# Transformer block with parallel attention, state-space mixer and gated feed-forward

A Trainium2 kernel in Tile, and a series of changes to it. Each change is traced through the code, then its result is given.

Weights stream through three `raw` slots, and `issue_split` turns each piece into an F32R `hi` and `lo` pair, three pieces ahead of use. TensorE multiplies each piece into one or four tiles of the five-slot `acc` PSUM tag, and every weight product is three matmuls over the split halves. Convolutions, attention heads, the state-space scan and the norms are Python generators: `spawn` runs a first step at once, and `advance`, called after every piece, admits later steps by the modelled clocks in `clk`. Unless `advance(True)` forces it, an urgent entry moves when it is ready or at every second advance; any other entry needs `ready_` and a backlog under `BEHIND`. Under `tc.manual_schedule()` the emitted order fixes each engine's queue, while slots and semaphores come from the pools and the tile framework.

## The inputs

The reference program's inputs, by name, type and shape:

~~~text
x: float32 [1, 512, 2048]
norm1_w: float32 [1, 2048]
w_in: float32 [1, 2048, 5648]
q_norm_w: float32 [1, 128]
k_norm_w: float32 [1, 128]
ssm_conv_w: float32 [1, 4, 1536]
ssm_conv_b: float32 [1, 1536]
dt_bias: float32 [1, 16]
a_log: float32 [1, 16]
d_skip: float32 [1, 16]
ssm_norm_w: float32 [1, 1024]
w_out: float32 [1, 2048, 2048]
norm2_w: float32 [1, 2048]
w_up: float32 [1, 2048, 11264]
ffn_conv_w: float32 [1, 3, 11264]
ffn_conv_b: float32 [1, 11264]
w_down: float32 [1, 5632, 2048]
~~~

## The kernel

This version passes the check below.

~~~python
import math
from contextlib import ExitStack
import concourse.bass as bass
import concourse.tile as tile
from concourse import mybir
from concourse._compat import with_exitstack
import concourse._compat as _compat
def _warn_once_fixed(msg, *args, **kwargs):
    kwargs.pop("level", None)
    pass
_compat.warn_once_per_call_stack = _warn_once_fixed
_compat.log.warn_once_per_call_stack = _warn_once_fixed
try:
    import concourse.bass as _b
    _b.log.warn_once_per_call_stack = _warn_once_fixed
except Exception:
    pass
F32 = mybir.dt.float32
F32R = mybir.dt.float32r
BF = mybir.dt.bfloat16
AF = mybir.ActivationFunctionType
OP = mybir.AluOpType
AX = mybir.AxisListType
D = 2048
S = 512
NK = D // 128
DH = 128
NH = 8
FF = 5632
NQ = 4
FT = FF // 128 // NQ
EPS = 1e-6
NEG = -1e30
_PC, _n = {}, 0
for _name, _w in (("nw1", 16), ("nw2", 16), ("sw", 8), ("qw", 1), ("kw", 1), ("dtb", 16),
                  ("alog", 16), ("dskip", 16), ("scw", 48), ("scb", 12)):
    _PC[_name] = _n
    _n += _w
NPC = _n
_PC["fcw"], _PC["fcb"], NPF = 0, 264, 352
def plan():
    L = []
    def fm(c0):
        L.extend(("fm", c0, h) for h in range(2))
    XB = 4096
    L.extend(("wide", XB, k) for k in range(0, NK, 2))
    fm(XB + 1024), fm(XB + 1280)
    L.extend(("z0", h, k) for h in range(2) for k in range(0, NK, 2))
    def pair(p):
        h = 2 * p
        fm(h * DH), fm(1024 + h * DH), fm(h * DH + DH)
        L.extend(("v", p, k) for k in range(0, NK, 4))
        fm(1024 + h * DH + DH)
    pair(0), pair(1)
    for i in range(4):
        fm(XB + 512 + i * 128)
    fm(XB + 1024 + 128), fm(XB + 1280 + 128)
    L.extend(("wide", 3072 + 512, k) for k in range(0, NK, 2))
    pair(2), pair(3)
    return L
OK_ORDER = list(range(8, 16)) + list(range(8))
def layout(x, norm1_w, w_in, q_norm_w, k_norm_w, ssm_conv_w, ssm_conv_b, dt_bias, a_log,
           d_skip, ssm_norm_w, w_out, norm2_w, w_up, ffn_conv_w, ffn_conv_b, w_down):
    import numpy as np
    c = np.ascontiguousarray
    xT = c(x[0].T.reshape(NK, 128, S))
    W = w_in[0].reshape(NK, 128, -1)
    def pack(blk):
        return blk.transpose(1, 0, 2).reshape(128, -1)
    wi, wz = [], []
    for kind, a, k in plan():
        if kind == "fm":
            wi.append(pack(W[k * 8:k * 8 + 8, :, a:a + 128]))
        elif kind == "wide":
            wi.append(pack(W[k:k + 2, :, a:a + 512]))
        elif kind == "v":
            wi.append(pack(W[k:k + 4, :, 2048 + a * 256:2048 + a * 256 + 256]))
        else:
            blk = W[k:k + 2]
            if a == 0:
                blk = np.concatenate([blk[:, :, 3072:3072 + 248], blk[:, :, 5632:5648]], axis=2)
            else:
                blk = blk[:, :, 3072 + 248:3072 + 512]
            wz.append(pack(blk))
    wi, wz = c(np.stack(wi)), c(np.stack(wz))
    Wo = w_out[0].reshape(NK, 128, D)
    wo = c(np.stack([pack(Wo[OK_ORDER[k:k + 2], :, :512]) for k in range(0, NK, 2)]
                    + [pack(Wo[OK_ORDER[k:k + 8], :, j * 128:j * 128 + 128])
                       for j in range(4, NK) for k in (0, 8)]))
    Wu = w_up[0].reshape(2, 8, 128, 2, FF // 128, 128)
    wu = c(Wu.transpose(4, 3, 0, 2, 1, 5).reshape(-1, 128, 1024))
    Wd = w_down[0].reshape(NQ, FT, 128, NK, 128)
    Wd = Wd.transpose(0, 3, 2, 1, 4)
    wda = c(Wd[:, :, :, :8].reshape(NQ * NK, 128, 1024))
    wdb = c(Wd[:, :, :, 8:].reshape(NQ * NK, 128, 384))
    pp = np.zeros((128, NPC), x.dtype)
    pf = np.zeros((128, NPF), x.dtype)
    def put(name, arr, pp=pp):
        pp[:, _PC[name]:_PC[name] + arr.shape[1]] = arr
    put("nw1", norm1_w[0].reshape(16, 128).T)
    put("nw2", norm2_w[0].reshape(16, 128).T)
    put("sw", ssm_norm_w[0].reshape(8, 128).T)
    put("qw", q_norm_w[0][:, None])
    put("kw", k_norm_w[0][:, None])
    for n, a in (("dtb", dt_bias), ("alog", a_log), ("dskip", d_skip)):
        put(n, np.broadcast_to(a[0][None], (128, 16)))
    put("scw", ssm_conv_w[0].reshape(4, 12, 128).transpose(2, 1, 0).reshape(128, 48))
    put("scb", ssm_conv_b[0].reshape(12, 128).T)
    put("fcw", ffn_conv_w[0].reshape(3, 88, 128).transpose(2, 1, 0).reshape(128, 264), pf)
    put("fcb", ffn_conv_b[0].reshape(88, 128).T, pf)
    return {"xT": xT, "wi": wi, "wz": wz, "wo": wo, "wu": wu, "wda": wda, "wdb": wdb, "pp": pp, "pf": pf}
class Paced:
    def __init__(self, eng, key, clk):
        self.eng, self.key, self.clk = eng, key, clk
    def cost(self, name, out, args):
        n = 1
        for d in out.shape[1:]:
            n *= d
        if self.key == "pe":
            if name == "transpose":
                return 0.11
            return (max(n * 1.7, 200) if args[0].dtype == F32 else max(n * 0.42, 55)) / 1000
        if self.key == "act":
            return 0.2 + 0.84 * n / 1000
        if self.key == "pool":
            return 0.5 + 0.17 * n
        if name in ("tensor_scalar", "tensor_copy"):
            return 0.08 + 0.6 * n / 1000
        if name == "reduce_max":
            n = 512
        return 0.08 + 1.05 * n / 1000
    def __getattr__(self, name):
        fn = getattr(self.eng, name)
        def call(out, *args, **kw):
            c = self.clk
            t = c[self.key]
            if c["last"][0] != self.key and self.key != "pe":
                t = max(t, c["last"][1])
            c[self.key] = t + self.cost(name, out, args)
            c["last"] = (self.key, c[self.key])
            return fn(out, *args, **kw)
        return call
@with_exitstack
def body(ctx, tc, xT, wi, wz, wo, wu, wda, wdb, pp, pf, outT, dbg={}):
    nc = tc.nc
    clk = {"pe": 0.0, "act": 0.0, "dve": 0.0, "pool": 0.0, "last": ("pe", 0.0)}
    V, A_, T, G = (Paced(e, k, clk) for e, k in
                   ((nc.vector, "dve"), (nc.scalar, "act"), (nc.tensor, "pe"), (nc.gpsimd, "pool")))
    consts = ctx.enter_context(tc.tile_pool(name="consts", bufs=1))
    wpool = ctx.enter_context(tc.tile_pool(name="w", bufs=3))
    psum = ctx.enter_context(tc.tile_pool(name="psum", bufs=4, space=bass.MemoryType.PSUM))
    dram = ctx.enter_context(tc.tile_pool(name="scratch", bufs=1, space=bass.MemoryType.DRAM))
    work = ExitStack()
    wk = work.enter_context(tc.tile_pool(name="work", bufs=1))
    ctx.enter_context(tc.manual_schedule())
    def acc_tile():
        return psum.tile([128, 512], F32, name="acc", bufs=5)
    def sm_tile():
        return psum.tile([128, 512], F32, name="sm", bufs=3)
    RW = 1024
    BEHIND = 3.0
    pieces = []
    raw_q = []
    state = {"dma": 0, "split": 0}
    def add_chunk(src, width, cuts, uses):
        ci = len(raw_q)
        raw_q.append((src, width))
        o = 0
        for w, u in zip(cuts, uses):
            pieces.append((ci, o, w, u))
            o += w
    raws, his, ready = {}, {}, {}
    def issue_dma(upto):
        while state["dma"] <= min(upto, len(raw_q) - 1):
            ci = state["dma"]
            src, width = raw_q[ci]
            r = wpool.tile([128, RW], F32, name="raw")
            nc.sync.dma_start(r[:, :width], src)
            raws[ci] = r
            state["dma"] += 1
    def issue_split(upto):
        while state["split"] <= min(upto, len(pieces) - 1):
            i = state["split"]
            ci, o, w, _ = pieces[i]
            issue_dma(ci)
            h = wpool.tile([128, 528], F32R, name="hi")
            l = wpool.tile([128, 528], F32R, name="lo")
            src = raws[ci][:, o:o + w]
            clk["last"] = ("pe", clk["pe"])
            A_.activation(h[:, :w], src, AF.Copy)
            V.tensor_tensor(l[:, :w], src, h[:, :w].bitcast(F32), op=OP.subtract)
            his[i] = (h, l)
            ready[i] = clk["dve"]
            state["split"] += 1
    def dump(n, ap):
        if n in dbg:
            nc.sync.dma_start(dbg[n], ap)
    A = [consts.tile([128, S], F32R, name=f"A{k}") for k in range(NK)]
    B = [consts.tile([128, S], F32R, name=f"B{k}") for k in range(NK)]
    C = [consts.tile([128, S], F32, name=f"C{k}") for k in range(NK)]
    par = consts.tile([128, NPC], F32, name="par")
    identf = consts.tile([128, 128], F32, name="identf")
    identb = consts.tile([128, 128], BF, name="identb")
    tri = consts.tile([128, 128], F32, name="tri")
    ones = consts.tile([128, 128], F32, name="ones")
    maskb = consts.tile([128, 256], BF, name="maskb")
    rbc = consts.tile([128, S], F32, name="rbc")
    rstd = consts.tile([128, 4], F32, name="rstd")
    epsms = consts.tile([128, 4], F32, name="epsms")
    nhalf = consts.tile([128, 8], F32, name="nhalf")
    ebase = consts.tile([128, 1], F32, name="ebase")
    ea_log = consts.tile([128, 16], F32, name="ea_log")
    def pc(name, i=0, n=1):
        o = _PC[name] + i
        return (p2["par"] if name[0] == "f" else par)[:, o:o + n]
    def make_consts():
        G.memset(nhalf, -0.5)
        G.memset(ebase, math.e)
        G.memset(ones, 1.0)
        G.memset(tri, 1.0)
        G.memset(identf, 1.0)
        G.affine_select(tri, tri, pattern=[[1, 128]], base=0, channel_multiplier=-1,
                        compare_op=OP.is_ge, fill=0.0)
        G.affine_select(identf, identf, pattern=[[1, 128]], base=0, channel_multiplier=-1,
                        compare_op=OP.is_equal, fill=0.0)
        V.tensor_copy(identb, identf)
        V.tensor_tensor(maskb[:, :128], tri, identf, op=OP.subtract)
        V.tensor_scalar(maskb[:, :128], maskb[:, :128], NEG, None, op0=OP.mult)
        V.memset(maskb[:, 128:], NEG)
    def stat_mm(ssq):
        p = sm_tile()
        for t in range(4):
            T.matmul(p[:, t:t + 1], ssq[:, t * 128:(t + 1) * 128], ones[:, 0:1], start=True, stop=True)
        V.tensor_scalar(rstd, p[:, 0:4], 1.0 / D, EPS, op0=OP.mult, op1=OP.add)
    def stat_bc():
        p = sm_tile()
        for t in range(4):
            T.transpose(p[:, t * 128:(t + 1) * 128], rstd[:, t:t + 1].to_broadcast([128, 128]), identf)
        A_.activation(rbc, p, AF.Copy)
    def g_norm1(ssq):
        yield
        stat_mm(ssq)
        V.tensor_scalar(epsms, rstd, EPS, None, op0=OP.mult)
        G.tensor_tensor(rstd, rstd, nhalf[:, 0:4], op=OP.pow)
        G.tensor_tensor(ea_log, ebase.to_broadcast([128, 16]), pc("alog", 0, 16), op=OP.pow)
        yield
        stat_bc()
        st["n1"] = True
    def tmp():
        return wk.tile([128, 516], F32, name="t", bufs=5)
    u_t = wk.tile([128, 516], F32, name="u")
    st = {}
    gens = []
    def spawn(g, urgent=False):
        step([g, 0.0, urgent, 0])
    def step(e):
        clk["last"] = ("pe", clk["pe"])
        old = clk["pe"], clk["act"], clk["dve"], clk["pool"]
        e[3] = 0
        try:
            say = next(e[0])
        except StopIteration:
            if e in gens:
                gens.remove(e)
            return
        if old != (clk["pe"], clk["act"], clk["dve"], clk["pool"]):
            e[1] = max(clk[k] for k in ("pe", "act", "dve", "pool") if k != "pool" or clk[k] != old[3]) + 0.3
        if e not in gens:
            e[2] = e[2] or say == "soon"
            gens.append(e)
        elif say == "soon":
            e[2] = True
        elif say == "later":
            e[2] = False
    def advance(force=False):
        for e in list(gens):
            e[3] += 1
            ready_ = clk["pe"] >= e[1]
            if force or (e[2] and (ready_ or e[3] > 1)) or \
                    (ready_ and max(clk["act"], clk["dve"]) < clk["pe"] + BEHIND):
                step(e)
    locks = set()
    def lock(n):
        while n in locks:
            yield
        locks.add(n)
    def ssm_group(g):
        return dict(xs=wk.tile([128, 4, 512], F32, name="xs"),
                    Bf=wk.tile([128, S], F32, name="Bf"), Bt=wk.tile([128, 4, 128], F32, name="Bt"),
                    Cf=wk.tile([128, S], F32, name="Cf"), sz=wk.tile([128, 4, 512], F32, name="sz"))
    def g_conv(acc, ci, sg, kind, fi):
        V.tensor_tensor(u_t[:, 3:515], acc, rbc, op=OP.mult)
        t = tmp()
        A_.activation(t[:, :S], u_t[:, 3:515], AF.Identity, bias=pc("scb", ci), scale=pc("scw", ci * 4 + 3))
        for j in range(3):
            V.scalar_tensor_tensor(t[:, :S], u_t[:, j:j + S], pc("scw", ci * 4 + j), t[:, :S],
                                   op0=OP.mult, op1=OP.add)
        yield
        if kind == "xs":
            s = tmp()[:, :S]
        else:
            s = sg[kind]
        A_.activation(s, t[:, :S], AF.Silu)
        yield
        yield
        if kind == "Cf":
            return
        p = sm_tile()
        for c in range(4):
            T.transpose(p[:, c * 128:(c + 1) * 128], s[:, c * 128:(c + 1) * 128], identf)
        dst = sg["xs"][:, :, fi * 128:(fi + 1) * 128] if kind == "xs" else sg["Bt"]
        A_.activation(dst, p.rearrange("p (c f) -> p c f", c=4), AF.Copy)
    dtr = wk.tile([128, 4, 16], F32, name="dtr")
    loga = wk.tile([128, 4, 16], F32, name="loga")
    def g_dt():
        yield
        f = lambda x: x.rearrange("p a b -> p (a b)")
        d = f(dtr)
        xde = wk.tile([128, 512], F32, name="xde")
        na, e, s, s2, q = (xde[:, i * 64:(i + 1) * 64] for i in range(5))
        V.scalar_tensor_tensor(na, d, -1.0, d, op0=OP.mult, op1=OP.min)
        G.tensor_tensor(e, ebase.to_broadcast([128, 64]), na, op=OP.pow)
        for _ in range(4):
            yield
        V.tensor_scalar(s, e, 2.0, None, op0=OP.add)
        V.reciprocal(s, s)
        V.tensor_tensor(s, e, s, op=OP.mult)
        V.tensor_tensor(s2, s, s, op=OP.mult)
        V.tensor_scalar(q, s2, 1.0 / 17, None, op0=OP.mult)
        for n in (15, 13, 11, 9, 7, 5, 3):
            V.scalar_tensor_tensor(q, q, 1.0 / n, s2, op0=OP.add, op1=OP.mult)
        V.scalar_tensor_tensor(q, q, 1.0, s, op0=OP.add, op1=OP.mult)
        V.tensor_scalar(d, d, 0.0, None, op0=OP.max)
        V.scalar_tensor_tensor(d, q, 2.0, d, op0=OP.mult, op1=OP.add)
        V.scalar_tensor_tensor(loga, dtr, -1.0, ea_log[:, None, :].to_broadcast([128, 4, 16]),
                               op0=OP.mult, op1=OP.mult)
        st["dt"] = True
    def g_ssm(g, sg):
        while "dt" not in st or "sz%d" % g not in st:
            yield
        hs = slice(g * 8, g * 8 + 8)
        acs = wk.tile([128, 4, 8], F32, name="acs")
        ex = wk.tile([128, 3, 4, 8], F32, name="ex")
        la = wk.tile([128, 4, 8], F32, name="la")
        V.tensor_copy(la, loga[:, :, hs])
        yield
        p = sm_tile()
        for i, m in enumerate((tri, ones)):
            T.matmul(p[:, i * 32:(i + 1) * 32], m, la.rearrange("p a b -> p (a b)"), start=True, stop=True)
        fl = lambda i: ex[:, i].rearrange("p a b -> p (a b)")
        V.tensor_copy(acs.rearrange("p a b -> p (a b)"), p[:, :32])
        V.tensor_copy(fl(2), p[:, 32:64])
        V.tensor_copy(fl(0), p[:, :32])
        V.tensor_tensor(fl(1), fl(2), fl(0), op=OP.subtract)
        A_.activation(ex, ex, AF.Exp)
        h = wk.tile([128, 512], F32, name="h")
        yield
        pr = sm_tile()
        T.transpose(pr[:32, :128], acs.rearrange("p a b -> p (a b)"), identf)
        row = wk.tile([32, 128], F32, name="row")
        V.tensor_copy(row, pr[:32, :128])
        drow = dram.tile([4, 8, 128], F32, name="drow%d" % g)
        nc.sync.dma_start(drow.rearrange("a b c -> (a b) c"), row)
        pb = sm_tile()
        for c in range(4):
            cs = slice(c * 128, (c + 1) * 128)
            T.matmul(pb[:, cs], sg["Bf"][:, cs], sg["Cf"][:, cs], start=True, stop=True)
        cbm = sg["Bf"].rearrange("p (a b) -> p a b", a=4)
        V.tensor_tensor(cbm, pb.rearrange("p (a b) -> p a b", a=4), tri[:, None, :].to_broadcast([128, 4, 128]),
                        op=OP.mult)
        bc = lambda x: x[:, :, None].to_broadcast([128, 8, 64])
        hv = lambda x: x.rearrange("p (a b) -> p a b", a=8)
        for c in range(4):
            cs = slice(c * 128, (c + 1) * 128)
            E = [wk.tile([128, 4, 128], F32, name="E", bufs=2) for _ in range(2)]
            for i in range(2):
                nc.sync.dma_start(E[i], drow[c:c + 1, 4 * i:4 * i + 4, :].to_broadcast([128, 4, 128]))
            yield
            yield
            for hh in range(8):
                V.tensor_scalar(E[hh // 4][:, hh % 4, :], E[hh // 4][:, hh % 4, :],
                                acs[:, c, hh:hh + 1], 0.0, op0=OP.subtract, op1=OP.min)
            for i in range(2):
                A_.activation(E[i], E[i], AF.Exp)
            yield
            xdt = wk.tile([128, 512], F32, name="xdt")
            xde = wk.tile([128, 512], F32, name="xde")
            V.tensor_tensor(hv(xdt), hv(sg["xs"][:, c, :]), bc(dtr[:, c, hs]), op=OP.mult)
            for i in range(2):
                V.tensor_tensor(E[i], E[i], cbm[:, c:c + 1, :].to_broadcast([128, 4, 128]), op=OP.mult)
            if c < 3:
                V.tensor_tensor(hv(xde), hv(xdt), bc(ex[:, 1, c, :]), op=OP.mult)
            yield
            yield
            pd = sm_tile()
            for hh in range(8):
                T.matmul(pd[:, hh * 64:(hh + 1) * 64], E[hh // 4][:, hh % 4, :],
                         xdt[:, hh * 64:(hh + 1) * 64], start=True, stop=True)
            y = wk.tile([128, 512], F32, name="y")
            V.tensor_tensor(hv(y), hv(sg["xs"][:, c, :]), bc(pc("dskip", g * 8, 8)), op=OP.mult)
            V.tensor_tensor(y, y, pd, op=OP.add)
            if c > 0:
                po = sm_tile()
                T.matmul(po, sg["Cf"][:, cs], h, start=True, stop=True)
                t = tmp()[:, :S]
                V.tensor_tensor(hv(t), hv(po), bc(ex[:, 0, c, :]), op=OP.mult)
                V.tensor_tensor(y, y, t, op=OP.add)
            if c < 3:
                ps = sm_tile()
                T.matmul(ps, sg["Bt"][:, c, :], xde, start=True, stop=True)
                if c == 0:
                    A_.activation(h, ps, AF.Copy)
                else:
                    V.tensor_tensor(hv(h), hv(h), bc(ex[:, 2, c, :]), op=OP.mult)
                    V.tensor_tensor(h, h, ps, op=OP.add)
            yield
            V.tensor_tensor(y, y, sg["sz"][:, c, :], op=OP.mult)
            t = tmp()[:, :S]
            ss = wk.tile([128, 1], F32, name="ss", bufs=2)
            A_.activation(t, y, AF.Square, accum_out=ss)
            V.tensor_scalar(ss, ss, 1.0 / 512, EPS, op0=OP.mult, op1=OP.add)
            G.tensor_tensor(ss, ss, nhalf[:, 0:1], op=OP.pow)
            V.tensor_scalar(y, y, ss, None, op0=OP.mult)
            yield
            yield
            pt = sm_tile()
            for f in range(4):
                T.transpose(pt[:, f * 128:(f + 1) * 128], y[:, f * 128:(f + 1) * 128], identf)
            for f in range(4):
                i = g * 4 + f
                A_.activation(C[8 + i][:, cs], pt[:, f * 128:(f + 1) * 128], AF.Copy, scale=pc("sw", i))
        st["ssm%d" % g] = True
    def g_q(acc, hd):
        qh = wk.tile([128, S], F32R, name="qh", bufs=2)
        ql = wk.tile([128, S], F32R, name="ql", bufs=2)
        A_.activation(qh, acc, AF.Copy, scale=pc("qw"))
        V.scalar_tensor_tensor(ql, acc, pc("qw"), qh.bitcast(F32), op0=OP.mult, op1=OP.subtract)
        sq = tmp()[:, :S]
        A_.activation(sq, acc, AF.Square)
        hd["q"] = (qh, ql)
        yield "soon"
        scq = wk.tile([128, 4], F32, name="scq", bufs=3)
        p = sm_tile()
        for t in range(4):
            T.matmul(p[:, t:t + 1], sq[:, t * 128:(t + 1) * 128], ones[:, 0:1], start=True, stop=True)
        V.scalar_tensor_tensor(scq, p[:, 0:4], 1.0 / DH, epsms, op0=OP.mult, op1=OP.add)
        G.tensor_tensor(scq, scq, nhalf[:, 0:4], op=OP.pow)
        V.tensor_scalar(scq, scq, DH ** -0.5, None, op0=OP.mult)
        hd["scq"] = scq
    def g_head(acc, hd):
        kt = wk.tile([128, S], F32, name="kt")
        A_.activation(kt, acc, AF.Copy, scale=pc("kw"))
        sq = tmp()[:, :S]
        A_.activation(sq, acc, AF.Square)
        yield "soon"
        rk = wk.tile([128, 4], F32, name="rk", bufs=2)
        p = sm_tile()
        for t in range(4):
            T.matmul(p[:, t:t + 1], sq[:, t * 128:(t + 1) * 128], ones[:, 0:1], start=True, stop=True)
        V.scalar_tensor_tensor(rk, p[:, 0:4], 1.0 / DH, epsms, op0=OP.mult, op1=OP.add)
        G.tensor_tensor(rk, rk, nhalf[:, 0:4], op=OP.pow)
        yield "later"
        yield from lock("kh")
        p = sm_tile()
        for t in range(4):
            T.transpose(p[:, t * 128:(t + 1) * 128], rk[:, t:t + 1].to_broadcast([128, 128]), identf)
        kh = wk.tile([128, S], F32R, name="kh")
        kl = wk.tile([128, S], F32R, name="kl")
        V.tensor_tensor(kt, kt, p, op=OP.mult)
        A_.activation(kh, kt, AF.Copy)
        V.tensor_tensor(kl, kt, kh.bitcast(F32), op=OP.subtract)
        qh, ql = hd["q"]
        for half in range(2):
            yield
            w = 256 * (half + 1)
            nb_ = half + 1
            Pt = [wk.tile([128, 512], F32, name="P", bufs=2) for _ in range(nb_)]
            def pv(i):
                return Pt[i][:, :w] if half else Pt[0][:, i * 256:(i + 1) * 256]
            ps = [sm_tile() for _ in range(nb_)]
            def sv(i):
                return ps[i][:, :w] if half else ps[0][:, i * 256:(i + 1) * 256]
            mx = wk.tile([128, 2], F32, name="mx", bufs=2)
            sm = wk.tile([128, 2], F32, name="sum", bufs=2)
            nb = wk.tile([128, 2], F32, name="nb", bufs=2)
            for i in range(2):
                qs = slice((2 * half + i) * 128, (2 * half + i + 1) * 128)
                T.matmul(sv(i), qh[:, qs], kh[:, :w], start=True, stop=False)
                T.matmul(sv(i), qh[:, qs], kl[:, :w], start=False, stop=False)
                T.matmul(sv(i), ql[:, qs], kh[:, :w], start=False, stop=False)
                o = w - 256 + 128 * i
                T.matmul(sv(i)[:, o:], identb, maskb[:, :w - o], start=False, stop=True)
                if half:
                    V.reduce_max(mx[:, i:i + 1], sv(i), axis=AX.X)
            if not half:
                V.reduce_max(mx, ps[0].rearrange("p (a b) -> p a b", a=2), axis=AX.X)
            V.scalar_tensor_tensor(nb, mx, -1.0, hd["scq"][:, 2 * half:2 * half + 2], op0=OP.mult, op1=OP.mult)
            for i in range(2):
                t = 2 * half + i
                A_.activation(pv(i), sv(i), AF.Exp, bias=nb[:, i:i + 1], scale=hd["scq"][:, t:t + 1],
                              accum_out=sm[:, i:i + 1])
            V.reciprocal(sm, sm)
            for i in range(2):
                V.tensor_scalar(pv(i), pv(i), sm[:, i:i + 1], None, op0=OP.mult)
            if half:
                locks.discard("kh")
            yield
            yield from lock("PT")
            ph = wk.tile([128, 4, 256], F32R, name="PTh")
            pl = wk.tile([128, 4, 256], F32R, name="PTl")
            for b2 in range(nb_):
                p = sm_tile()
                for b in range(2):
                    for i in range(2):
                        T.transpose(p[:, b * 256 + i * 128:b * 256 + (i + 1) * 128],
                                    pv(i)[:, (2 * b2 + b) * 128:(2 * b2 + b + 1) * 128], identf)
                hv = ph[:, 2 * b2:2 * b2 + 2, :].rearrange("p a b -> p (a b)")
                A_.activation(hv, p, AF.Copy)
                V.tensor_tensor(pl[:, 2 * b2:2 * b2 + 2, :].rearrange("p a b -> p (a b)"), p,
                                hv.bitcast(F32), op=OP.subtract)
            yield
            while "v" not in hd["pair"]:
                yield
            vh, vl = hd["pair"]["v"]
            po = sm_tile()
            hc = slice((hd["i"] % 2) * 128, (hd["i"] % 2) * 128 + 128)
            nkb = 2 * nb_
            for b in range(nkb):
                T.matmul(po[:, :256], vh[:, b, hc], ph[:, b, :], start=b == 0, stop=False)
                T.matmul(po[:, :256], vh[:, b, hc], pl[:, b, :], start=False, stop=False)
                T.matmul(po[:, :256], vl[:, b, hc], ph[:, b, :], start=False, stop=b == nkb - 1)
            locks.discard("PT")
            A_.activation(C[hd["i"]][:, half * 256:(half + 1) * 256], po[:, :256], AF.Copy)
        st["head%d" % hd["i"]] = True
    def mm3(out, ah, al, bh, bl, first, last):
        T.matmul(out, ah, bh, start=first, stop=False)
        T.matmul(out, ah, bl, start=False, stop=False)
        T.matmul(out, al, bh, start=False, stop=last)
    def fm_uses(R, k0, nks, nk_tot, box, done):
        uses = []
        for nk in nks:
            def use(h, l, k0=k0, nk=nk):
                if k0 == 0:
                    box["acc"] = acc_tile()
                for kk in range(nk):
                    k = k0 + kk
                    rh, rl = R(k)
                    mm3(box["acc"], h[:, kk * 128:(kk + 1) * 128], l[:, kk * 128:(kk + 1) * 128], rh, rl,
                        k == 0, k == nk_tot - 1)
                if k0 + nk == nk_tot:
                    done(box["acc"])
            uses.append(use)
            k0 += nk
        return uses
    def wide_use(R, k, box, done, pre=None):
        def use(h, l):
            if pre is not None:
                pre(k)
            if k == 0:
                box["acc"] = [acc_tile() for _ in range(4)]
            rh, rl = R(k)
            for t in range(4):
                ts_ = slice(t * 128, (t + 1) * 128)
                mm3(box["acc"][t], h[:, ts_], l[:, ts_], rh, rl, k == 0, k == NK - 1)
                if k == NK - 1:
                    done(t, box["acc"][t])
        return use
    def tok_use(k0, nk, cols, box, done):
        def use(h, l):
            if k0 == 0:
                box["acc"] = [acc_tile() for _ in range(4)]
            edge = k0 == 0 or k0 + nk == NK
            order = [(kk, t) for t in range(4) for kk in range(nk)] if edge else \
                    [(kk, t) for kk in range(nk) for t in range(4)]
            for kk, t in order:
                k = k0 + kk
                ts_ = slice(t * 128, (t + 1) * 128)
                cc = slice(kk * cols, (kk + 1) * cols)
                o = box["acc"][t][:, :cols]
                T.matmul(o, A[k][:, ts_], h[:, cc], start=k == 0, stop=False)
                T.matmul(o, A[k][:, ts_], l[:, cc], start=False, stop=False)
                T.matmul(o, B[k][:, ts_], h[:, cc], start=False, stop=k == NK - 1)
                if k == NK - 1:
                    done(t, box["acc"][t])
        return use
    XR = lambda k: (A[k], B[k])
    ssq_box = {}
    def load_x(k):
        t = tmp()[:, :S]
        nc.sync.dma_start(t, xT[k])
        ssq_box[k] = t
    def prep_x(k):
        t = ssq_box.pop(k)
        A_.activation(A[k], t, AF.Copy, scale=pc("nw1", k))
        V.scalar_tensor_tensor(B[k], t, pc("nw1", k), A[k].bitcast(F32), op0=OP.mult, op1=OP.subtract)
        if k == 0:
            ssq_box["s"] = wk.tile([128, S], F32, name="y")
            A_.activation(ssq_box["s"], t, AF.Square)
        else:
            A_.activation(t, t, AF.Square)
            V.tensor_tensor(ssq_box["s"], ssq_box["s"], t, op=OP.add)
    sgs = {}
    ii = [0, 0]
    def next_src(kind):
        j = 1 if kind == "z0" else 0
        src = (wz if j else wi)[ii[j]]
        ii[j] += 1
        return src
    def add_fm(done):
        box = {}
        for h in range(2):
            add_chunk(next_src("fm"), 1024, [512, 512], fm_uses(XR, 8 * h, [4, 4], NK, box, done))
    def conv_done(g, kind, ci, fi=0):
        def done(acc):
            if g not in sgs:
                sgs[g] = ssm_group(g)
            spawn(g_conv(acc, ci, sgs[g], kind, fi), True)
        return done
    def wide(done, srcs, R, pre=None, tok=False):
        box = {}
        for k in range(0, NK, 2):
            mk = (lambda kk: tok_use(kk, 1, 512, box, done)) if tok else \
                 (lambda kk: wide_use(R, kk, box, done, pre))
            add_chunk(srcs(k), 1024, [512, 512], [mk(k), mk(k + 1)])
    def first_pre(k):
        if k + 4 < NK:
            load_x(k + 4)
        if k + 3 < NK:
            prep_x(k + 3)
        if k == NK - 2:
            spawn(g_norm1(ssq_box["s"]), True)
    first_acc = {}
    def g_first():
        while "n1" not in st:
            yield
        for t in range(4):
            spawn(g_conv(first_acc[t], t, sgs[0], "xs", t), True)
            yield
            yield
    def done_first(t, acc):
        first_acc[t] = acc
        if t == 3:
            sgs[0] = ssm_group(0)
            spawn(g_first(), True)
    wide(done_first, lambda k: next_src("wide"), XR, pre=first_pre)
    add_fm(conv_done(0, "Bf", 8))
    add_fm(conv_done(0, "Cf", 10))
    def z0_done(half):
        def done(t, acc):
            sz = sgs[0]["sz"]
            if half == 0:
                V.scalar_tensor_tensor(dtr[:, t, :], acc[:, 248:264], rstd[:, t:t + 1], pc("dtb", 0, 16),
                                       op0=OP.mult, op1=OP.add)
                A_.activation(sz[:, t, 0:248], acc[:, 0:248], AF.Silu, scale=rstd[:, t:t + 1])
                if t == 3:
                    spawn(g_dt())
            else:
                A_.activation(sz[:, t, 248:512], acc[:, 0:264], AF.Silu, scale=rstd[:, t:t + 1])
                if t == 3:
                    st["sz0"] = True
                    spawn(g_ssm(0, sgs[0]))
        return done
    for half in range(2):
        box = {}
        for k in range(0, NK, 2):
            add_chunk(next_src("z0"), 528, [528], [tok_use(k, 2, 264, box, z0_done(half))])
    def add_pair(p):
        pr = {}
        hds = [{"i": 2 * p + i, "pair": pr} for i in range(2)]
        add_fm(lambda acc: spawn(g_q(acc, hds[0])))
        add_fm(lambda acc: spawn(g_head(acc, hds[0])))
        add_fm(lambda acc: spawn(g_q(acc, hds[1])))
        box, vb = {}, {}
        def v_done(t, acc):
            if t == 0:
                vb["v"] = (wk.tile([128, 4, 256], F32R, name="vh"), wk.tile([128, 4, 256], F32R, name="vl"))
            vh, vl = vb["v"]
            A_.activation(vh[:, t, :], acc[:, :256], AF.Copy, scale=rstd[:, t:t + 1])
            V.scalar_tensor_tensor(vl[:, t, :], acc[:, :256], rstd[:, t:t + 1], vh[:, t, :].bitcast(F32),
                                   op0=OP.mult, op1=OP.subtract)
            if t == 3:
                pr["v"] = vb["v"]
        for k in range(0, NK, 4):
            add_chunk(next_src("v"), 1024, [512, 512],
                      [tok_use(k, 2, 256, box, v_done), tok_use(k + 2, 2, 256, box, v_done)])
        add_fm(lambda acc: spawn(g_head(acc, hds[1])))
    add_pair(0)
    add_pair(1)
    for i in range(4):
        add_fm(conv_done(1, "xs", 4 + i, i))
    add_fm(conv_done(1, "Bf", 9))
    add_fm(conv_done(1, "Cf", 11))
    def z1_done(t, acc):
        A_.activation(sgs[1]["sz"][:, t, :], acc, AF.Silu, scale=rstd[:, t:t + 1])
        if t == 3:
            st["sz1"] = True
            spawn(g_ssm(1, sgs[1]))
    wide(z1_done, lambda k: next_src("wide"), XR, tok=True)
    add_pair(2)
    add_pair(3)
    def split_mix(i):
        k = OK_ORDER[i]
        name = "ssm%d" % ((k - 8) // 4) if k >= 8 else "head%d" % k
        while name not in st:
            advance(True)
        dump("mix%d" % k, C[k])
        A_.activation(A[i], C[k], AF.Copy)
        V.tensor_tensor(B[i], C[k], A[i].bitcast(F32), op=OP.subtract)
        nc.sync.dma_start(C[k], xT[k])
    p2 = {}
    def phase2():
        while gens:
            advance(True)
        work.close()
        pool = ctx.enter_context(tc.tile_pool(name="work2", bufs=1))
        p2["pool"] = pool
        p2["D1"] = [pool.tile([128, S], F32R, name=f"D1_{k}") for k in range(NK)]
        p2["D2"] = [pool.tile([128, S], F32R, name=f"D2_{k}") for k in range(NK)]
        p2["par"] = pool.tile([128, NPF], F32, name="par2")
        nc.sync.dma_start(p2["par"], pf)
        p2["ssq"] = pool.tile([128, S], F32, name="ssq2")
        p2["ug"] = pool.tile([128, 516], F32, name="ug")
        p2["uv"] = pool.tile([128, 516], F32, name="uv")
        V.memset(p2["ug"][:, 0:2], 0.0)
        V.memset(p2["uv"][:, 0:2], 0.0)
    def tmp2():
        return p2["pool"].tile([128, S], F32, name="t2", bufs=5)
    def g_norm2():
        yield
        yield
        stat_mm(p2["ssq"])
        G.tensor_tensor(rstd, rstd, nhalf[:, 0:4], op=OP.pow)
        yield
        stat_bc()
        st["n2"] = True
    def g_x2(acc, j):
        if "pool" not in p2:
            phase2()
        V.tensor_tensor(C[j], acc, C[j], op=OP.add)
        yield
        dump("x2_%d" % j, C[j])
        A_.activation(p2["D1"][j], C[j], AF.Copy, scale=pc("nw2", j))
        V.scalar_tensor_tensor(p2["D2"][j], C[j], pc("nw2", j), p2["D1"][j].bitcast(F32),
                               op0=OP.mult, op1=OP.subtract)
        if j == 0:
            A_.activation(p2["ssq"], C[j], AF.Square)
        else:
            q = tmp2()
            A_.activation(q, C[j], AF.Square)
            V.tensor_tensor(p2["ssq"], p2["ssq"], q, op=OP.add)
        if j == NK - 1:
            spawn(g_norm2())
    def out_first(t, acc):
        spawn(g_x2(acc, t))
    MR = lambda k: (A[k], B[k])
    out_start = len(pieces)
    wide(out_first, lambda k: wo[k // 2], MR)
    for j in range(4, NK):
        box = {}
        for h in range(2):
            add_chunk(wo[8 + (j - 4) * 2 + h], 1024, [512, 512],
                      fm_uses(MR, 8 * h, [4, 4], NK, box, lambda acc, j=j: spawn(g_x2(acc, j))))
    X2 = lambda k: (p2["D1"][k], p2["D2"][k])
    def g_up(acc, ci, which, fb, ti):
        while "n2" not in st:
            yield
        u = p2["ug" if which == 0 else "uv"]
        V.tensor_tensor(u[:, 2:514], acc, rbc, op=OP.mult)
        t = tmp2()
        A_.activation(t, u[:, 2:514], AF.Identity, bias=pc("fcb", ci), scale=pc("fcw", ci * 3 + 2))
        for j in range(2):
            V.scalar_tensor_tensor(t, u[:, j:j + S], pc("fcw", ci * 3 + j), t, op0=OP.mult, op1=OP.add)
        yield
        if which == 0:
            fb["s"] = tmp2()
            A_.activation(fb["s"], t, AF.Silu)
            return
        V.tensor_tensor(t, fb["s"], t, op=OP.mult)
        A_.activation(A[ti], t, AF.Copy)
        V.tensor_tensor(B[ti], t, A[ti].bitcast(F32), op=OP.subtract)
    GR = lambda k: (A[k], B[k])
    def down_done(q, j):
        def done(acc):
            V.tensor_tensor(C[j], acc, C[j], op=OP.add)
            if q == NQ - 1:
                nc.sync.dma_start(outT[j], C[j])
        return done
    for q in range(NQ):
        for ti in range(FT):
            fb = {}
            for which in range(2):
                ft = q * FT + ti
                box = {}
                done = lambda acc, ci=which * (FF // 128) + ft, which=which, fb=fb, ti=ti: \
                    spawn(g_up(acc, ci, which, fb, ti))
                for h in range(2):
                    add_chunk(wu[(ft * 2 + which) * 2 + h], 1024, [512, 512],
                              fm_uses(X2, 8 * h, [4, 4], NK, box, done))
        for j in range(0, NK, 2):
            bx = [{}, {}]
            for jj in range(2):
                add_chunk(wda[q * NK + j + jj], 1024, [512, 512],
                          fm_uses(GR, 0, [4, 4], FT, bx[jj], None))
            for jj in range(2):
                add_chunk(wdb[q * NK + j + jj], 384, [384],
                          fm_uses(GR, 8, [3], FT, bx[jj], down_done(q, j + jj)))
    load_x(0)
    nc.sync.dma_start(par, pp)
    issue_dma(0)
    for k in range(1, 4):
        load_x(k)
    make_consts()
    V.memset(u_t[:, 0:3], 0.0)
    prep_x(0)
    issue_split(0)
    prep_x(1)
    issue_split(1)
    prep_x(2)
    issue_split(2)
    mix_at = {}
    for j in range(NK):
        mix_at.setdefault(j - (3 if j < 14 else 2), []).append(j)
    for i, (ci, o, w, use) in enumerate(pieces):
        issue_dma(ci + 3)
        clk["pe"] = max(clk["pe"], ready.get(i, 0.0))
        use(*his.pop(i))
        issue_split(i + 3)
        for j in mix_at.get(i - out_start, ()):
            split_mix(j)
        advance()
    while gens:
        advance(True)
    if "pool" not in p2:
        work.close()
_DRAM = ["xT", "wi", "wz", "wo", "wu", "wda", "wdb", "pp", "pf"]
def kernel(**inputs):
    import numpy as _np
    import concourse.bacc as _bacc
    import concourse.tile as _tile
    from concourse.bass_utils import run_bass_kernel_spmd as _run
    nc = _bacc.Bacc("TRN2", target_bir_lowering=False, num_devices=1)
    arrays = layout(**{k: _np.asarray(v) for k, v in inputs.items()})
    args = [nc.dram_tensor(n, arrays[n].shape, mybir.dt.from_np(arrays[n].dtype), kind="ExternalInput").ap()
            for n in _DRAM]
    args.append(nc.dram_tensor("outT", (NK, 128, S), F32, kind="ExternalOutput").ap())
    with _tile.TileContext(nc) as tc:
        body(tc, *args)
    r = _run(nc, [arrays], core_ids=[0])
    y = r.results[0]["outT"].reshape(D, S)
    return _np.ascontiguousarray(y.T)[None]
~~~

## The check

Each version is built for the chip and then run in the instruction-level simulator with its race detector on. The run must end, and the outputs must be finite and agree with the reference within bounds. A version can fail by a data race (a PSUM bank conflict among them), a semaphore race, a deadlock, NaN or inf, wrong values, a read of memory that it has not written, or a refusal by the build. The simulator fills memory that was never written with NaN and refuses most reads of bytes that still belong to an earlier tile. Tile gives a tile its slot at its first write; tiles of one tag take their slots in the order in which the code first writes them, while other ready work may be reordered; a deadlock over slots is found when the kernel is built.

## Change 1, to the kernel above

~~~diff
--- before.py
+++ after.py
@@ -158,7 +158,7 @@
     def sm_tile():
         return psum.tile([128, 512], F32, name="sm", bufs=3)
     RW = 1024
-    BEHIND = 3.0
+    BEHIND = 2.5
     pieces = []
     raw_q = []
     state = {"dma": 0, "split": 0}
@@ -175,7 +175,11 @@
             ci = state["dma"]
             src, width = raw_q[ci]
             r = wpool.tile([128, RW], F32, name="raw")
-            nc.sync.dma_start(r[:, :width], src)
+            if ci == 0:
+                nc.sync.dma_start(r[:, :512], src[:, :512])
+                nc.sync.dma_start(r[:, 512:width], src[:, 512:])
+            else:
+                nc.sync.dma_start(r[:, :width], src)
             raws[ci] = r
             state["dma"] += 1
     def issue_split(upto):
@@ -186,11 +190,9 @@
             h = wpool.tile([128, 528], F32R, name="hi")
             l = wpool.tile([128, 528], F32R, name="lo")
             src = raws[ci][:, o:o + w]
-            clk["last"] = ("pe", clk["pe"])
             A_.activation(h[:, :w], src, AF.Copy)
             V.tensor_tensor(l[:, :w], src, h[:, :w].bitcast(F32), op=OP.subtract)
             his[i] = (h, l)
-            ready[i] = clk["dve"]
             state["split"] += 1
     def dump(n, ap):
         if n in dbg:
@@ -590,9 +592,11 @@
         nc.sync.dma_start(t, xT[k])
         ssq_box[k] = t
     def prep_x(k):
-        t = ssq_box.pop(k)
+        t = ssq_box[k]
         A_.activation(A[k], t, AF.Copy, scale=pc("nw1", k))
         V.scalar_tensor_tensor(B[k], t, pc("nw1", k), A[k].bitcast(F32), op0=OP.mult, op1=OP.subtract)
+    def sq_x(k):
+        t = ssq_box.pop(k)
         if k == 0:
             ssq_box["s"] = wk.tile([128, S], F32, name="y")
             A_.activation(ssq_box["s"], t, AF.Square)
@@ -627,6 +631,7 @@
             load_x(k + 4)
         if k + 3 < NK:
             prep_x(k + 3)
+            sq_x(k + 3)
         if k == NK - 2:
             spawn(g_norm1(ssq_box["s"]), True)
     first_acc = {}
@@ -810,13 +815,20 @@
     for k in range(1, 4):
         load_x(k)
     make_consts()
+    A_.activation(nhalf[:, 7:8], nhalf[:, 7:8], AF.Copy)
+    warm = psum.tile([128, 512], F32, name="acc", bufs=5)
+    for _ in range(10):
+        T.matmul(warm[:, :128], ones, ones, start=True, stop=True)
     V.memset(u_t[:, 0:3], 0.0)
     prep_x(0)
     issue_split(0)
+    sq_x(0)
+    issue_split(1)
     prep_x(1)
-    issue_split(1)
+    sq_x(1)
     prep_x(2)
     issue_split(2)
+    sq_x(2)
     mix_at = {}
     for j in range(NK):
         mix_at.setdefault(j - (3 if j < 14 else 2), []).append(j)
~~~

The change lowers `BEHIND`, splits the first `raw` load in two, drops the `clk["last"]` reset and `ready` update from `issue_split`, moves squaring into `sq_x`, and adds warm-up matmuls. Two things are to be checked: whether the repaced `g_head` and `g_ssm` emit their reads of `kt`, `qh`, `vh` and `xs` before those slots' next writes, and whether `warm` frees its `acc` slot in time.

Piece 39 spawns the first `g_ssm` and `add_pair` starts at piece 40, so both stand behind piece 24 on PE. `warm` takes one `acc` slot; its matmuls precede the first `wide`, and the slot is back before piece 16 needs it.

Without `ready`, `clk["pe"]` only sums TensorE costs and stays under 70 through piece 24, while the GpSimd work of `make_consts` puts `dve` past 114. So `ready_` is false after any vector work, and urgent `g_first` moves on `e[3] > 1`, every second advance. With two yields per tile it reads tile 0 after piece 16, tile 1 after 20, tile 2 after 24.

Piece 24 opens `z0` with four `acc` tiles while `first_acc[2]` and `first_acc[3]` hold two of five slots: the fourth waits and PE stops. Pieces 24 to 26 keep all three `hi` slots, so the `hi` write of piece 27 waits on ACT and its `lo` subtract on DVE. The read that frees `first_acc[2]` is emitted behind that subtract.

Verdict: it deadlocks.

Result: the version deadlocked.

~~~text
DeadlockException: Deadlock detected!
Tile hi_773 (needed by I-775, InstActivation from kernel.py::141) is waiting for a slot of tag 'hi' (without tag= or offset=, a tile's tag is its name) of pool 'w' (bufs=3); all of that tag's slots are held by hi_691, hi_709, hi_739.
Tile acc_748 (needed by I-767, InstMatmult from kernel.py::141) is waiting for a slot of tag 'acc' (without tag= or offset=, a tile's tag is its name) of pool 'psum' (bufs=5); all of that tag's slots are held by acc_208, acc_209, acc_745, acc_746, acc_747.
Tile raw_858 (needed by I-859, InstDMACopy from kernel.py::182) is waiting for a slot of tag 'raw' (without tag= or offset=, a tile's tag is its name) of pool 'w' (bufs=3); all of that tag's slots are held by raw_743, raw_790, raw_820.
[cut]
~~~

## Change 2, to the kernel above

~~~diff
--- before.py
+++ after.py
@@ -614,7 +614,7 @@
         def done(acc):
             if g not in sgs:
                 sgs[g] = ssm_group(g)
-            spawn(g_conv(acc, ci, sgs[g], kind, fi), True)
+            spawn(g_conv(acc, ci, sgs[g], kind, fi))
         return done
     def wide(done, srcs, R, pre=None, tok=False):
         box = {}
@@ -628,7 +628,7 @@
         if k + 3 < NK:
             prep_x(k + 3)
         if k == NK - 2:
-            spawn(g_norm1(ssq_box["s"]), True)
+            spawn(g_norm1(ssq_box["s"]))
     first_acc = {}
     def g_first():
         while "n1" not in st:
~~~

The change spawns `g_norm1` and every `g_conv` started by `conv_done` without the urgent flag, leaving their later steps to the ordinary pacing test in `advance`. Two things are to be checked: whether each `g_conv` emits its writes of `Bf`, `Bt`, `Cf` and `xs` before `g_ssm` reads them, and whether `stat_bc` writes `rbc` before the `Bf` convolution of group 0 reads it.

`z0_done` spawns group 0's `g_ssm` at piece 39; the `Bf` and `Cf` convolutions start at pieces 19 and 23. A `z0` piece adds 2.66 to `clk["pe"]` and about 0.64 to `act` and `dve`, so the backlog sinks under `BEHIND`: `Bf` is written after piece 21, `Cf` after 25, `Bt` after 27. The urgent `xs` convolutions end by piece 32. Group 1 has the same sixteen pieces between its last convolution and its `g_ssm`.

`g_norm1` emits its powers after piece 14 and may resume at 170.79. `clk["pe"]` is 170.08 after piece 16 and 172.66 after 17, where `dve` at 173.91 lies within 3.0, so `stat_bc` comes then. The `Bf` convolution reads `rbc` at piece 19.

Piece 24 takes four of five `acc` slots. Urgent `g_first` reads tile 0 after piece 17, tile 1 after 20 and tile 2 after 23, because an empty step leaves `e[1]` already passed. Only `first_acc[3]` remains: 1 + 4 = 5.

Verdict: it passes the check.

Result: the version passed the check.

## Change 3, to the kernel above

This one passes the check and is taken as given; a later change starts from it.

~~~diff
--- before.py
+++ after.py
@@ -158,7 +158,7 @@
     def sm_tile():
         return psum.tile([128, 512], F32, name="sm", bufs=3)
     RW = 1024
-    BEHIND = 3.0
+    BEHIND = 2.5
     pieces = []
     raw_q = []
     state = {"dma": 0, "split": 0}
@@ -175,7 +175,11 @@
             ci = state["dma"]
             src, width = raw_q[ci]
             r = wpool.tile([128, RW], F32, name="raw")
-            nc.sync.dma_start(r[:, :width], src)
+            if ci == 0:
+                nc.sync.dma_start(r[:, :512], src[:, :512])
+                nc.sync.dma_start(r[:, 512:width], src[:, 512:])
+            else:
+                nc.sync.dma_start(r[:, :width], src)
             raws[ci] = r
             state["dma"] += 1
     def issue_split(upto):
@@ -214,9 +218,9 @@
         o = _PC[name] + i
         return (p2["par"] if name[0] == "f" else par)[:, o:o + n]
     def make_consts():
+        G.memset(ones, 1.0)
         G.memset(nhalf, -0.5)
         G.memset(ebase, math.e)
-        G.memset(ones, 1.0)
         G.memset(tri, 1.0)
         G.memset(identf, 1.0)
         G.affine_select(tri, tri, pattern=[[1, 128]], base=0, channel_multiplier=-1,
@@ -590,9 +594,11 @@
         nc.sync.dma_start(t, xT[k])
         ssq_box[k] = t
     def prep_x(k):
-        t = ssq_box.pop(k)
+        t = ssq_box[k]
         A_.activation(A[k], t, AF.Copy, scale=pc("nw1", k))
         V.scalar_tensor_tensor(B[k], t, pc("nw1", k), A[k].bitcast(F32), op0=OP.mult, op1=OP.subtract)
+    def sq_x(k):
+        t = ssq_box.pop(k)
         if k == 0:
             ssq_box["s"] = wk.tile([128, S], F32, name="y")
             A_.activation(ssq_box["s"], t, AF.Square)
@@ -627,6 +633,7 @@
             load_x(k + 4)
         if k + 3 < NK:
             prep_x(k + 3)
+            sq_x(k + 3)
         if k == NK - 2:
             spawn(g_norm1(ssq_box["s"]), True)
     first_acc = {}
@@ -810,13 +817,20 @@
     for k in range(1, 4):
         load_x(k)
     make_consts()
+    A_.activation(nhalf[:, 7:8], nhalf[:, 7:8], AF.Copy)
+    warm = psum.tile([128, 512], F32, name="acc", bufs=5)
+    for _ in range(10):
+        T.matmul(warm[:, :128], ones, ones, start=True, stop=True)
     V.memset(u_t[:, 0:3], 0.0)
     prep_x(0)
     issue_split(0)
+    sq_x(0)
+    issue_split(1)
     prep_x(1)
-    issue_split(1)
+    sq_x(1)
     prep_x(2)
     issue_split(2)
+    sq_x(2)
     mix_at = {}
     for j in range(NK):
         mix_at.setdefault(j - (3 if j < 14 else 2), []).append(j)
~~~

## Change 4, on top of change 3

~~~diff
--- before.py
+++ after.py
@@ -648,7 +648,7 @@
         first_acc[t] = acc
         if t == 3:
             sgs[0] = ssm_group(0)
-            spawn(g_first(), True)
+            spawn(g_first())
     wide(done_first, lambda k: next_src("wide"), XR, pre=first_pre)
     add_fm(conv_done(0, "Bf", 8))
     add_fm(conv_done(0, "Cf", 10))
@@ -674,9 +674,9 @@
     def add_pair(p):
         pr = {}
         hds = [{"i": 2 * p + i, "pair": pr} for i in range(2)]
-        add_fm(lambda acc: spawn(g_q(acc, hds[0])))
-        add_fm(lambda acc: spawn(g_head(acc, hds[0])))
-        add_fm(lambda acc: spawn(g_q(acc, hds[1])))
+        add_fm(lambda acc: spawn(g_q(acc, hds[0]), 2))
+        add_fm(lambda acc: spawn(g_head(acc, hds[0]), 2))
+        add_fm(lambda acc: spawn(g_q(acc, hds[1]), 2))
         box, vb = {}, {}
         def v_done(t, acc):
             if t == 0:
@@ -690,7 +690,7 @@
         for k in range(0, NK, 4):
             add_chunk(next_src("v"), 1024, [512, 512],
                       [tok_use(k, 2, 256, box, v_done), tok_use(k + 2, 2, 256, box, v_done)])
-        add_fm(lambda acc: spawn(g_head(acc, hds[1])))
+        add_fm(lambda acc: spawn(g_head(acc, hds[1]), 2))
     add_pair(0)
     add_pair(1)
     for i in range(4):
~~~

The change spawns `g_first` without the urgent flag and passes `2` as the `urgent` argument at the `g_q` and `g_head` spawns in `add_pair`. Two things are to be checked: whether the convolutions that `g_first` starts read the four `first_acc` tiles before later `acc` tiles need their slots, and whether they write all of `sgs[0]["xs"]` before `g_ssm` reads it.

`first_acc` holds four of five `acc` slots and piece 24 opens `z0` with four more tiles, so tile 2's `g_conv` must start by the advance after piece 23. Unflagged, `g_first` needs `ready_` and a backlog under `BEHIND`, 2.5. Tile 0 is read after piece 16. After piece 19 the `Bf` convolution has `dve` 3.7 ahead of `pe`, so tile 1 waits until after piece 20. The empty second yield passes after piece 22. At piece 23 the `Cf` convolution puts `dve` 3.7 ahead again, and tile 2 is refused.

At piece 24 `first_acc[2]` and `first_acc[3]` leave three slots: the fourth `z0` tile waits and PE stops. Pieces 24 to 26 hold the three `hi` slots, so piece 27's `hi` write waits on ACT and its `lo` subtract on DVE. The read of `first_acc[2]` is emitted behind that subtract, which closes the circle.

`g_ssm` is spawned at piece 39 and the spawns given `2` begin at piece 43, all behind the stopped matmul, so the reads of `xs` are never reached.

Verdict: it deadlocks.

Result: the version deadlocked.

~~~text
DeadlockException: Deadlock detected!
Tile hi_779 (needed by I-781, InstActivation from kernel.py::141) is waiting for a slot of tag 'hi' (without tag= or offset=, a tile's tag is its name) of pool 'w' (bufs=3); all of that tag's slots are held by hi_697, hi_715, hi_739.
Tile acc_754 (needed by I-773, InstMatmult from kernel.py::141) is waiting for a slot of tag 'acc' (without tag= or offset=, a tile's tag is its name) of pool 'psum' (bufs=5); all of that tag's slots are held by acc_208, acc_209, acc_751, acc_752, acc_753.
Tile raw_858 (needed by I-859, InstDMACopy from kernel.py::182) is waiting for a slot of tag 'raw' (without tag= or offset=, a tile's tag is its name) of pool 'w' (bufs=3); all of that tag's slots are held by raw_749, raw_796, raw_826.
[cut]
~~~

## Change 5, to the kernel above

~~~diff
--- before.py
+++ after.py
@@ -628,13 +628,13 @@
         if k + 3 < NK:
             prep_x(k + 3)
         if k == NK - 2:
-            spawn(g_norm1(ssq_box["s"]), True)
+            spawn(g_norm1(ssq_box["s"]))
     first_acc = {}
     def g_first():
         while "n1" not in st:
             yield
         for t in range(4):
-            spawn(g_conv(first_acc[t], t, sgs[0], "xs", t), True)
+            spawn(g_conv(first_acc[t], t, sgs[0], "xs", t))
             yield
             yield
     def done_first(t, acc):
~~~

The change spawns `g_norm1`, and the four `xs` convolutions that `g_first` starts, without the urgent flag. Two things are to be checked: whether the suspended `g_conv` generators emit their last reads of `t` tiles before later tiles of that five-slot tag need those slots, and whether `g_norm1` reaches `stat_bc` and writes `rbc` before the `Bf` `g_conv` reads it.

A suspended `xs` convolution keeps one tile of tag `t`: its `t` before the `AF.Silu`, its `s` after. `Bf` and `Cf` write tiles of their own and stay urgent, so they drop their `t` within two advances, by pieces 21 and 25. Tiles 0 to 2, `Cf` and one new `s` make five. Tile 3 starts after piece 26, with `Cf` past its `Silu`: four and one new `s` make five again. Each `s` write is the last read of its own `t`, so five slots suffice.

The powers in `g_norm1` end at 170.49, so `e[1]` is 170.79. `clk["pe"]` is 170.08 after piece 16 and 172.66 after 17, where `dve` at 173.91 is within 3.0; `stat_bc` is emitted then. `Bf` reads `rbc` at piece 19.

Piece 24 takes four of five `acc` slots. `g_first` is still urgent and reads tile 0 after piece 17, tile 1 after 20, tile 2 after 23. Only `first_acc[3]` is left unread, and 1 + 4 = 5. Each `z0` piece adds 2.66 to `clk["pe"]` and about 0.64 to `act` and `dve`, so the `xs` writes end before piece 39 spawns `g_ssm`.

Verdict: it passes the check.

Result: the version passed the check.

## Change 6, to the kernel above

~~~diff
--- before.py
+++ after.py
@@ -452,14 +452,14 @@
         A_.activation(kt, acc, AF.Copy, scale=pc("kw"))
         sq = tmp()[:, :S]
         A_.activation(sq, acc, AF.Square)
-        yield "soon"
+        yield
         rk = wk.tile([128, 4], F32, name="rk", bufs=2)
         p = sm_tile()
         for t in range(4):
             T.matmul(p[:, t:t + 1], sq[:, t * 128:(t + 1) * 128], ones[:, 0:1], start=True, stop=True)
         V.scalar_tensor_tensor(rk, p[:, 0:4], 1.0 / DH, epsms, op0=OP.mult, op1=OP.add)
         G.tensor_tensor(rk, rk, nhalf[:, 0:4], op=OP.pow)
-        yield "later"
+        yield
         yield from lock("kh")
         p = sm_tile()
         for t in range(4):
~~~

The change replaces the `"soon"` and `"later"` yields in `g_head` with plain yields, so its statistics step follows ordinary pacing. Two things are to be checked: whether `g_head` for `hds[0]` emits its last read of the single `kt` slot before `g_head` for `hds[1]` writes it, and whether the matmuls on `sq` are emitted before later tiles of tag `t` need its slot.

`kt` has one slot. In the first pair `hds[0]` writes it at piece 47 and `hds[1]` at piece 63. The statistics step waits for `e[1]` at 258.93: `clk["pe"]` is 258.76 after piece 48 and 261.35 after 49, where `dve` at 263.59 is within 3.0. `lock("kh")` is free, so the `kl` subtract, the last read of `kt`, is emitted after piece 52. The first head discards `"kh"` after piece 62, the second head emits its `kl` subtract after 66, and the next pair writes `kt` at 71. Later writes of `kt` are also at least eight pieces apart.

Tag `t` has five slots. The first `sq` is written at piece 47 and its matmuls are emitted after 49, with no other `t` tile written between. The second is written at 63 and read after 65; between them `g_ssm` writes two `t` tiles whose use ends in their own steps, so three of five are taken. No `g_head` exists before piece 47, so the `acc` order around piece 24 is untouched.

Verdict: it passes the check.

Result: the version passed the check.
